# A change to a kernel

A Trainium2 kernel in raw Bass. Each change is traced through the code before it is run; then its result is given, and at the end why.

## The inputs

From the reference program:

~~~python
D_MODEL = 1024
BATCH = 1
SEQ = 256
DEPTH = 1
CHUNK = 64
N_PREV_CHUNKS = 8
BAND = N_PREV_CHUNKS + 1
D_MIX = D_MODEL
HEAD_DIM = 64
ATTN_WIDTH = D_MIX // 2
N_ATTN_HEADS = ATTN_WIDTH // HEAD_DIM
CONV_WIDTH = D_MIX // 4
CONV_K = 3
POOL_WIDTH = D_MIX - ATTN_WIDTH - CONV_WIDTH
POOL_WINDOWS = (2, 4, 8, 16)
N_POOL_GROUPS = len(POOL_WINDOWS)
POOL_GROUP = POOL_WIDTH // N_POOL_GROUPS
REL_CLIP = 128
D_IN = 3 * ATTN_WIDTH + 3 * CONV_WIDTH + POOL_WIDTH
D_FF = 4 * D_MODEL
EPS = 1e-6
NEG_INF = -1e30
DEPTH_2 = 2
MEM_DIM = D_MODEL // 4
MEM_HEADS = MEM_DIM // HEAD_DIM
MEM_LEN = 256
FOX_DIM = D_MODEL - MEM_DIM
FOX_HEADS = FOX_DIM // HEAD_DIM
CONV_DIM = D_MODEL - MEM_DIM
CONV_WIDTH_2 = 31
Q_BLOCK = 128
D_FF_2 = ((8 * D_MODEL // 3 + 127) // 128) * 128
N_EXPERTS = 8
TOP_K = 2
EXPERT_FF = 7 * D_MODEL // 2
EXPERT_BLOCK = 128
N_FOX = (DEPTH_2 + 1) // 2
N_CONV = DEPTH_2 // 2
NEG_INF_2 = -1e30
_drawn_inputs = setup_inputs
def setup_inputs(seed=0):
    out = dict(first_inputs(seed))
    for name, value in second_inputs(seed + 1).items():
        if name != "x":
            out[name + "_2"] = value
    return out
def setup_inputs(seed=0):
    import zlib
    import numpy as np
    out = dict(_drawn_inputs(seed))
    spreads = {}
    factors = {'q_norm_g': 6.065,
     'k_norm_g': 6.351,
     'rel_bias': 5.111,
     'norm_mix_2': 8.0,
     'norm_mem_2': 8.0,
     'norm_ffn_2': 5.003,
     'g_mq_2': 8.0,
     'g_mk_2': 8.0,
     'fox_g_q_2': 8.0,
     'fox_g_k_2': 8.0,
     'conv_b_in_2': 8.0,
     'conv_dw_b_2': 31.204,
     'conv_ln_g_2': 41.022,
     'conv_ln_b_2': 64.0}
    for name, (base, spread) in spreads.items():
        noise = np.random.default_rng([zlib.crc32(name.encode()), seed]).standard_normal(out[name].shape)
        drawn = base * np.exp(spread * noise) if base else spread * noise
        out[name] = __import__('jax').numpy.asarray(drawn.astype(out[name].dtype))
    for name, factor in factors.items():
        out[name] = (out[name] * factor).astype(out[name].dtype)
    return out
~~~

## The kernel

This version passes the check below. Parts that the changes do not touch are left out, as marked.

~~~python
from collections import namedtuple
from contextlib import ExitStack
import concourse.bass as bass
from concourse import mybir
F32 = mybir.dt.float32
F32R = mybir.dt.float32r
I32 = mybir.dt.int32
U32 = mybir.dt.uint32
ALU = mybir.AluOpType
ACT = mybir.ActivationFunctionType
AX_X = mybir.AxisListType.X
P = 128
D = 1024
KT = D // P
S = 256
NB = S // P
HD = 64
# ... lines 18 to 22 left out
FOX_HEADS = 12
MEM_HEADS = 4
CONV_K = 3
# ... lines 26 to 33 stand in the diff
MOE_GRANULES = 6 * MOE_CHUNKS
MOE_TSTEPS = 3 + MOE_CHUNKS
AHEAD = 3
PICKG_CHUNK, GATHER_CHUNK = 3, MOE_CHUNKS - 1
NORM1, NORM2, NMEM0, NMIX0, NFFN0, NMEM1, NMIX1, NFFN1 = range(8)
# ... lines 39 to 45 stand in the diff
REL_LEN = 2 * 255 + 1
def bcast(ap, n):
    return bass.AP(ap.tensor, ap.offset, [*[list(d) for d in ap.ap], [0, n]])
def a_at(buf, name, kt, n=1):
    i = (A_STAGES.index(name) * KT + kt) % A_TILES
    return buf[:, i:i + n, :]
def plan():
    at, n = {}, dict(g=0, t=0, j=0)
    kinds = []
    def stage(name, g=0, t="", j=0):
        at[name] = dict(n)
        n["g"] += g
        n["t"] += len(t)
        kinds.extend(t)
        n["j"] += j
# ... lines 61 to 81 left out
    stage("fq1", t="aa")
    stage("pv1", t="bbbbbb")
    stage("out1", g=4, j=2)
    stage("nffn0", t="bbbb")
    stage("ff1", g=34, t="b" * (11 + len(MEM_CHUNKS)))
# ... lines 87 to 95 stand in the diff
    return at, "".join(kinds)
def block_kernel(nc, a, out):
    at, tkinds = plan()
    is_out_job = [False] * at["moe"]["j"]
    for name in ("out0", "out1", "out2"):
        for k in range(2):
            is_out_job[at[name]["j"] + k] = True
    stream = []
    def rows(w, r0, kts, c0, n):
        return w[r0:r0 + kts * P, c0:c0 + n].rearrange("(t p) n -> p t n", p=P)
    def project(w, c0, n):
        for half in range(2):
            stream.append(([(rows(w, half * 512, 4, c0, n), 0, 4)], 4, n))
    def project_out(w, order):
        for half in range(2):
            tiles = order[4 * half:4 * half + 4]
# ... lines 112 to 116 left out
    conv_in, conv_out = a["conv_w_in_2"][0], a["conv_w_out_2"][0]
    kv = a["w_mem_kv_2"]
    eg, eu, ed = a["moe_w_gate_2"][0], a["moe_w_up_2"][0], a["moe_w_down_2"][0]
    FF0_CHUNKS = w1.shape[1] // 512
    FF1_CHUNKS = fg.shape[1] // 256
# ... lines 122 to 128 stand in the diff
    for c in range(FF0_CHUNKS + 1):
        if c < FF0_CHUNKS:
            project(w1, c * 512, 512)
        else:
            stream.append(([(rows(kv[0], 0, 4, 0, 512), 0, 4)], 4, 512))
# ... lines 134 to 137 left out
    for c0, n in FOX_JOBS:
        project(fox_in, c0, n)
    project_out(fox_out, MIX_ORDER[1])
    for c in range(FF1_CHUNKS + 1):
        if c < FF1_CHUNKS:
            for half in range(2):
                stream.append(([(rows(w, half * 512, 4, c * 256, 256), None, u) for u, w in enumerate((fg, fu))], 4, 512))
        else:
            stream.append(([(rows(kv[1], 0, 4, 0, 512), 0, 4)], 4, 512))
        if c >= 1:
# ... lines 148 to 154 stand in the diff
    raw_count, seen = [], [0] * NRAW
    for g, (parts, _, _) in enumerate(stream):
        seen[g % NRAW] += 16 * len(parts)
        raw_count.append(seen[g % NRAW])
# ... lines 159 to 162 left out
    with ctx:
        def sb(name, shape, dt=F32, stack=ctx):
            return stack.enter_context(nc.sbuf_tensor(name, shape, dt))
        def sem(name):
            return ctx.enter_context(nc.semaphore(name))
# ... lines 168 to 172 left out
        a_hi = sb("a_hi", [P, A_TILES, S], F32R)
        a_lo = sb("a_lo", [P, A_TILES, S], F32R)
        ident = sb("ident", [P, P])
# ... lines 176 to 184 left out
        eps = sb("eps", [P, 1])
        sb("pad1", [P, 104])
        mixers = ExitStack()
        scratch = sb("scratch", [P, D], stack=mixers)
        qT = sb("qT", [P, 8, S], stack=mixers)
        kT = sb("kT", [P, 8, S], stack=mixers)
# ... lines 191 to 202 stand in the diff
        rel_row = sb("rel_row", [REL_HEADS, REL_LEN + 1], stack=layer)
        gbT, gcT = qT[:, 4:6, :], qT[:, 6:8, :]
        hiT, mT = kT[:, 4:6, :], kT[:, 6:8, :]
        pool_w = sb("pool_w", [P, 2, P], stack=layer)
        zT = sb("zT", [P, 2, S + 2], stack=layer)
# ... lines 208 to 214 left out
        layer = ExitStack()
# ... lines 216 to 219 left out
        fb = sb("fb", [P, FOX_HEADS], stack=layer)
        lf = sb("lf", [P, 4, NB, FOX_HEADS], stack=layer)
        cT = sb("cT", [FOX_HEADS, S], stack=layer)
        layer.close()
        layer = ExitStack()
# ... lines 225 to 239 stand in the diff
        layer.close()
        mixers.close()
# ... lines 242 to 278 left out
        gates = sb("gates", [P, NB, 2 * N_EXPERTS], stack=moes)
# ... lines 280 to 283 left out
        bank = [ctx.enter_context(nc.psum_tensor(f"bank{i}", [P, 512], F32)) for i in range(8)]
# ... lines 285 to 289 left out
        hi_made, lo_made, w_used = sem("hi_made"), sem("lo_made"), sem("w_used")
        start_in, mem_in, const_in, early_in, l1_in, l2_in, moe_in = (
            sem(n) for n in ("start_in", "mem_in", "const_in", "early_in", "l1_in", "l2_in", "moe_in"))
        rel_in, rel_ext, rel_out, rel_band, rel_back = (
            sem(n) for n in ("rel_in", "rel_ext", "rel_out", "rel_band", "rel_back"))
        pool_zero = sem("pool_zero")
        ss_made, rstd_made = sem("ss_made"), sem("rstd_made")
        kv_act, kv_dve = sem("kv_act"), sem("kv_dve")
        t_psum, t_act, t_dve = sem("t_psum"), sem("t_act"), sem("t_dve")
        j_act, j_dve, x_upd = sem("j_act"), sem("j_dve"), sem("x_upd")
        sq_made, qss_made, qroot_made, qk_made = (sem(n) for n in ("sq_made", "qss_made", "qroot_made", "qk_made"))
        s_psum, s_sb, s_max, s_exp = sem("s_psum"), sem("s_sb"), sem("s_max"), sem("s_exp")
        p_made, p_psum, p_sb, o_first = sem("p_made"), sem("p_psum"), sem("p_sb"), sem("o_first")
        y_made, m_made, pool_psum, cp_hi, cp_lo = (sem(n) for n in ("y_made", "m_made", "pool_psum", "cp_hi", "cp_lo"))
        edges_zero = sem("edges_zero")
# ... lines 305 to 311 stand in the diff
        z_made, zhi_made, zlo_made, gap_made, router_hi_made, router_lo_made, r_sb, rt_psum, r_psum, g_exp, ch_made, rk_psum, items_made = (
            sem(n) for n in ("z_made", "zhi_made", "zlo_made", "gap_made", "router_hi_made", "router_lo_made", "r_sb", "rt_psum", "r_psum", "g_exp", "ch_made", "rk_psum", "items_made"))
        pickg_zero, pickg_made, pick_made, y_act, y_dve, sc_psum = sem("pickg_zero"), sem("pickg_made"), sem("pick_made"), sem("y_act"), sem("y_dve"), sem("sc_psum")
        act_own, dve_own, pool_own = sem("act_own"), sem("dve_own"), sem("pool_own")
        out_done = sem("out_done")
# ... lines 317 to 320 left out
        def act_steps(t):
            return sum(k in "ab" for k in tkinds[:t + 1])
        def dve_steps(t):
            return sum(k in "bd" for k in tkinds[:t + 1])
        CHUNK_STEP = {c: c - 1 + (c >= PICKG_CHUNK) + 2 * (c > GATHER_CHUNK) for c in range(1, MOE_CHUNKS + 1)}
        PICKG_STEP, GATHER_STEP = PICKG_CHUNK - 1, GATHER_CHUNK + 1
        TA, TD, TM = act_steps(len(tkinds)), dve_steps(len(tkinds)), len(tkinds)
        def plain_jobs(j):
            return sum(not o for o in is_out_job[:j + 1])
        LOADS = dict(
            const=[(hcol[0:HD, :], a["g_heads"]),
                   (hcol[HD:P, :], a["g_heads"]), (negtri[:], a["c_negtri"]), (iota[:], a["c_iota"]),
                   (masks[:], a["c_masks"][:, :, 0, 0:P])],
# ... lines 334 to 346 stand in the diff
        PAIRS += [Pair(None, 6 + p, kvm1, 256 + p * P, None, N1MQ, 2 * p, "mix1", p, at[("pvm1a", "pvm1b")[p]]["t"])
# ... lines 348 to 354 stand in the diff
        def root_at(pair, half, b):
            c = b * NORM_HEADS[pair.root] + pair.root_col + half
            return hroot[:, pair.root, c:c + 1]
# ... lines 358 to 363 left out
        MQ1, MQ2 = 3 * FOXW + FOX_HEADS, 1536
        memq, memk = qT[:, 6:8, :], kT[:, 6:8, :]
# ... lines 366 to 423 left out
        def _(pool):
            pool.memset(pool_w[:], 0.0).then_inc(pool_zero, 1)
            own = [1]
            pool.memset(mhalf[:], -0.5).then_inc(pool_own, 1)
            def roots(mean, sums, count, width, done):
                own[0] += 1
                pool.tensor_scalar(mean, sums, 1.0 / count, EPS, ALU.mult, ALU.add).then_inc(pool_own, 1)
                pool.wait_ge(pool_own, own[0])
                pool.tensor_tensor(done, mean, mhalf[:, 0:width], ALU.pow)\
                    .then_inc(rstd_made if count == D else qroot_made, 1)
            def norm(n):
                pool.wait_ge(ss_made, 2 * (n + 1))
                roots(ms[:, n, :], ss[:, n, :], D, NB, rstd[:, n, :])
# ... lines 437 to 443 stand in the diff
                pool.wait_ge(pool_own, own[0])
            def pool_window(n):
# ... lines 446 to 456 left out
            pool.wait_ge(early_in, 16 * (len(LOADS["early"]) + 4))
# ... lines 458 to 488 left out
        def _(pe):
            def t_bank(t):
                if t >= 2:
                    if tkinds[t - 2] in "bd":
                        pe.wait_ge(t_dve, dve_steps(t - 2))
                    else:
                        pe.wait_ge(t_act, act_steps(t - 2))
                return bank[6 + t % 2]
            def tstep(t, sources):
                b = t_bank(t)
                for k, src in enumerate(sources):
                    mm = pe.transpose(b[:, k * P:(k + 1) * P], src, ident[:])
                mm.then_inc(t_psum, 1)
            def parts3(outs, hi, lo, wh, wl, start, stop):
                for o, h, l in zip(outs, wh, wl):
                    pe.matmul(o, hi, h, start=start, stop=False)
                    pe.matmul(o, hi, l, start=False, stop=False)
# ... lines 506 to 514 stand in the diff
                    wl = w_lo[:, slot, kk * n:(kk + 1) * n]
# ... lines 516 to 522 stand in the diff
                    wh = [w_hi[:, slot, kk * D + h * 512:kk * D + (h + 1) * 512] for h in range(2)]
                    wl = [w_lo[:, slot, kk * D + h * 512:kk * D + (h + 1) * 512] for h in range(2)]
                    for b, o in enumerate(outs):
                        mm = parts3(o, lhs(0, kt0 + kk, b), lhs(1, kt0 + kk, b), wh, wl,
                                    first and kk == 0, last and kk == 1)
                mm.then_inc(w_used, 1)
            def a_tile(name):
                return lambda part, kt, b: a_at((a_hi, a_lo)[part], name, kt)[:, 0, b * P:(b + 1) * P]
# ... lines 531 to 535 left out
            def x_t(name, half):
                norm_t(name, half, x, x_upd, at_x[name] - 2 + 2 * half)
            def norm_ready(name, half):
                pe.wait_ge(t_dve, dve_steps(at[name]["t"] + 2 * half + 1))
            def copied(j):
                pe.wait_ge(j_act, plain_jobs(j))
                pe.wait_ge(j_dve, plain_jobs(j))
            def job_half(j, g, n, name, half, middle=None):
                outs = [bank[JOB_BANK[j] + b][:, 0:n] for b in range(NB)]
                before = [i for i in range(j) if JOB_BANK.get(i) == JOB_BANK[j]]
                if half == 0 and before:
                    copied(before[-1])
                pe.wait_ge(lo_made, g + half + 1)
                across(g + half, n, a_tile(name), 4 * half, outs, half == 0, half == 1, middle)
            def out_jobs(stage, mixed, name, fill):
                g = at[stage]["g"]
                for i in range(4):
                    half, k = i // 2, i % 2
                    outs = [bank[2 - 2 * k + b][:] for b in range(NB)]
                    pe.wait_ge(lo_made, g + i + 1)
                    def middle(kk):
                        fill(i, kk)
                        if i == 3 and kk == 2:
                            x_t(name, 0)
                    across(g + i, 512, a_tile(mixed), 4 * half, outs, half == 0, half == 1, middle)
# ... lines 561 to 576 left out
            def cols_t(t, src, cols):
                tstep(t, [src[:, b, c:c + P] for c in cols for b in range(NB)])
# ... lines 579 to 730 left out
                def middle(kk):
                    if kk == 2:
                        copied(j1 + 3 + 2 * n)
                        three_t(at[("fq0", "fq1")[n]]["t"], 384 * n)
# ... lines 735 to 808 left out
            for c in range(FF1_CHUNKS + 1):
# ... lines 810 to 824 left out
                if c < FF1_CHUNKS:
                    pe.wait_ge(lo_made, g + 1)
# ... lines 827 to 830 left out
                if c >= 1:
                    pe.wait_ge(t_dve, dve_steps(t - 1))
                    if c == 1:
                        pe.wait_ge(x_upd, at_x["ff1"])
                    pe.wait_ge(lo_made, g + 1)
# ... lines 836 to 902 stand in the diff
                    x_t("nffn1", 1)
                norm_ready("nffn1", half)
                for kt in range(4 * half, 4 * half + 4):
                    hi, lo = (a_at(part, "nffn1", kt)[:, 0, :] for part in (a_hi, a_lo))
                    for n, (w, tile) in enumerate(((router_hi, hi), (router_lo, hi), (router_hi, lo))):
                        mm = pe.matmul(bank[4][0:N_EXPERTS, 0:S], w[:, kt, :], tile,
                                       start=kt == 0 and n == 0, stop=kt == KT - 1 and n == 2)
            mm.then_inc(r_psum, 1)
            pe.wait_ge(r_sb, 1)
            for b in range(NB):
                mm = pe.transpose(bank[5][:, b * N_EXPERTS:(b + 1) * N_EXPERTS], logit_t[:, b * P:(b + 1) * P],
                                  ident[0:N_EXPERTS, 0:N_EXPERTS])
            mm.then_inc(rt_psum, 1)
# ... lines 916 to 920 left out
            for s in range(NB):
                mm = pe.matmul(bank[4][:, 16:24], negtri[:, 0, P:S], chosen[:, s, :], start=s == 0, stop=s == 1)
# ... lines 923 to 926 left out
            def gather(k, dst):
                for kk in range(4):
                    kt = 4 * k + kk
                    for b in range(NB):
                        for part in (z_hi, z_lo):
                            mm = pe.matmul(dst[:, kk * P:(kk + 1) * P], part[:, b, kt * P:(kt + 1) * P], pick[:, b, :],
# ... lines 933 to 947 left out
            with pe.Fori(0, items) as i:
# ... lines 949 to 952 left out
                def chunk_t(c):
                    pe.wait_ge(h_made, i * MOE_CHUNKS + (HM + c))
                    t_free(CHUNK_STEP[c])
                    for kt in range(4):
                        mm = pe.transpose(bank[6 + (TM + CHUNK_STEP[c]) % 2][:, kt * P:(kt + 1) * P],
# ... lines 958 to 1006 left out
        def _(act):
# ... lines 1008 to 1010 left out
            def chained(ins):
                own[0] += 1
                ins.then_inc(act_own, 1)
                act.wait_ge(act_own, own[0])
# ... lines 1015 to 1020 left out
            def hi_to(g):
                while done[0] <= min(g, NG + AHEAD - 1):
                    hi(done[0])
                    done[0] += 1
# ... lines 1025 to 1070 left out
            def copy_out(j, g_end, dst, n):
                act.wait_ge(w_used, g_end + 1)
                act.activation(dst, bank[JOB_BANK[j]][:, 0:dst.shape[-1]], ACT.Copy, scale=rstd[:, n, 0:1]).then_inc(j_act, 1)
# ... lines 1074 to 1102 left out
            def square_heads(src, c0, nh, ready):
                copied(ready)
                if squared[0] >= 1:
                    act.wait_ge(qss_made, squared[0])
                squared[0] += 1
                act.activation(scratch[:, 0:NB * nh * HD].rearrange("p (b c) -> p b c", b=NB), src[:, :, c0:c0 + nh * HD], ACT.Square)\
                    .then_inc(sq_made, 1)
            def copied(j):
                if j is not None:
                    act.wait_ge(j_act, plain_jobs(j))
                    act.wait_ge(j_dve, plain_jobs(j))
            def t_copy(t, dst, gain=None):
                act.wait_ge(t_psum, t + 1)
                k = dst.shape[1]
                src = bank[6 + t % 2][:, 0:k * S].rearrange("p (k s) -> p k s", k=k)
                if gain is None:
                    act.activation(dst, src, ACT.Copy).then_inc(t_act, 1)
                else:
                    act.activation(dst, src, ACT.Copy, scale=hcol[:, gain:gain + 1]).then_inc(t_act, 1)
# ... lines 1122 to 1304 left out
            for c in range(FF1_CHUNKS + 1):
                first = g + (0 if c == 0 else 2 + 3 * (c - 1))
# ... lines 1307 to 1314 left out
                if c < FF1_CHUNKS:
                    hi_to(first + 3)
                    act.wait_ge(w_used, first + 2)
                    for b in range(NB):
                        act.activation(f_sb[:, c % 2, b, 256:512], bank[4 + b][:, 0:256], ACT.Silu,
                                       scale=rstd[:, NFFN0, b:b + 1]).then_inc(silu_made, 1)
# ... lines 1321 to 1381 stand in the diff
            act.wait_ge(moe_in, 16 * len(LOADS["moe"]))
            act.activation(router_hi[:], router[:], ACT.Copy).then_inc(router_hi_made, 1)
            out_norm("out2", "nffn1", NFFN1)
            act.wait_ge(rstd_made, NFFN1 + 1)
            act.wait_ge(z_made, 2 * NB)
            for b in range(NB):
                act.activation(z_hi[:, b, :], zrow[:, b, :], ACT.Copy, scale=rstd[:, NFFN1, b:b + 1]).then_inc(zhi_made, 1)
# ... lines 1389 to 1391 left out
            def xg_hi_out(k, src):
                act.activation(xg_hi[:, 4 * k:4 * k + 4, :], src[:].rearrange("p (k s) -> p k s", k=4), ACT.Copy)\
                    .then_inc(t_act, 1)
# ... lines 1395 to 1444 left out
        def _(dve):
            own = [0]
            done = [0]
            def chained(ins):
                own[0] += 1
                ins.then_inc(dve_own, 1)
                dve.wait_ge(dve_own, own[0])
# ... lines 1452 to 1456 left out
            def lo_to(g):
                while done[0] <= min(g, NG + AHEAD - 1):
                    lo(done[0])
                    done[0] += 1
            def t_lo(t, dst, hi_part, scales=(1.0, 1.0)):
# ... lines 1462 to 1466 left out
                else:
                    for k in range(2):
                        ins = dve.scalar_tensor_tensor(dst[:, k, :], src[:, k * S:(k + 1) * S], scales[k],
# ... lines 1470 to 1482 left out
            def copy_out(j, g_end, dst, n):
                dve.wait_ge(w_used, g_end + 1)
                dve.tensor_scalar(dst, bank[JOB_BANK[j] + 1][:, 0:dst.shape[-1]], rstd[:, n, 1:2], None, ALU.mult)\
                    .then_inc(j_dve, 1)
# ... lines 1487 to 1514 left out
            def sum_heads(q):
                nh = NORM_HEADS[q]
                dve.wait_ge(sq_made, q + 1)
                dve.tensor_reduce(hsum[:, q, 0:NB * nh], scratch[:, 0:NB * nh * HD].rearrange("p (h d) -> p h d", d=HD), AX_X, ALU.add)\
                    .then_inc(qss_made, 1)
            def scale_heads(q, src, c0):
                nh = NORM_HEADS[q]
                dve.wait_ge(qroot_made, q + 1)
                for b in range(NB):
                    v = src[:, b, c0:c0 + nh * HD].rearrange("p (h d) -> p h d", d=HD)
                    ins = dve.tensor_tensor(v, v, bcast(hroot[:, q, b * nh:(b + 1) * nh], HD), ALU.mult)
                ins.then_inc(qk_made, 1)
# ... lines 1527 to 1634 left out
            for k in range(2):
                ins = dve.scalar_tensor_tensor(a_at(a_lo, "mix0", 6 + k)[:, 0, :], bank[4][:, k * S:(k + 1) * S], pscale[:, k:k + 1],
# ... lines 1637 to 1661 left out
            for b in range(NB):
                ins = dve.tensor_tensor(lf[:, 0, b, :], proj1[:, b, 3 * FOXW:3 * FOXW + FOX_HEADS], fb[:], ALU.add)
# ... lines 1664 to 1726 left out
            for c in range(FF1_CHUNKS + 1):
                first = g + (0 if c == 0 else 2 + 3 * (c - 1))
# ... lines 1729 to 1733 left out
                if c < FF1_CHUNKS:
                    lo_to(first + 3)
                    for b in range(NB):
                        dve.wait_ge(silu_made, 2 * c + b + 1)
                        dve.scalar_tensor_tensor(f_sb[:, c % 2, b, 0:256], bank[4 + b][:, 256:512],
                                                 rstd[:, NFFN0, b:b + 1], f_sb[:, c % 2, b, 256:512],
                                                 ALU.mult, ALU.mult).then_inc(h_made, 1)
# ... lines 1741 to 1813 stand in the diff
            dve.wait_ge(r_psum, 1)
            dve.tensor_copy(logit_t[:], bank[4][0:N_EXPERTS, 0:S]).then_inc(r_sb, 1)
            dve.wait_ge(rt_psum, 1)
            chained(dve.tensor_copy(logit[:], bank[5][:, 0:NB * N_EXPERTS].rearrange("p (b e) -> p b e", b=NB)))
# ... lines 1818 to 1854 left out
            def y_out():
                for half in range(2):
                    cols = slice(half * 512, (half + 1) * 512)
                    ins = dve.scalar_tensor_tensor(y_lo[:, cols], bank[half][:], slot_gate[:], y_hi[:, cols].bitcast(F32),
# ... lines 1859 to 1954 left out
        conv_dw_2=np.ascontiguousarray(cols(v["conv_dw_2"][0], CONV_TILES).transpose(0, 2, 1)),
# ... lines 1956 to 1980 left out
~~~

## The check

Each version is built for the chip and then run in the instruction-level simulator with its race detector on. The run must end, and the outputs must be finite and agree with the reference within bounds. A version can fail by a data race, a semaphore race, a deadlock, NaN or inf, wrong values, a read of memory that it has not written, or a refusal by the build. The simulator fills memory that was never written with NaN and refuses most reads of bytes that still belong to an earlier tile.

## Change 1, to the kernel above

~~~diff
--- before.py
+++ after.py
@@ -26,8 +26,10 @@
 POOL_WINDOWS = (2, 4, 8, 16)
 DW_K = 31
 CONV_TILES = 6
-PE_TAPS = 16
-N_DIAG = 12
+PE_TAPS = 20
+TAP_PAIRS = PE_TAPS // 2
+DIAG_PAIRS = 12
+TAP_BANK = (2, 4, 0, 2, 0, 4)
 N_EXPERTS = 8
 EXPERT_FF = 3584
 MOE_CHUNKS = EXPERT_FF // 512
@@ -39,7 +41,7 @@
 A_STAGES = ("norm1", "mix0", "norm2", "nmix0", "mix1", "nffn0", "nmix1", "mix2", "nffn1")
 A_TILES = 12
 MEM_CHUNKS = range(2, 6)
-MIX_ORDER = ((0, 1, 2, 3, 4, 5, 6, 7), (6, 7, 0, 1, 2, 3, 4, 5), (0, 1, 2, 3, 4, 5, 6, 7))
+MIX_ORDER = ((0, 1, 2, 3, 4, 5, 6, 7), (6, 7, 0, 1, 2, 3, 4, 5), (6, 7, 0, 1, 2, 3, 4, 5))
 N0K, N0Q, N1MK, N1MQ, N1K0, N1Q0, N1K1, N1Q1, N2MK, N2MQ = range(10)
 NORM_HEADS = (8, 8, 4, 4, 6, 6, 6, 6, 4, 4)
 GQ0, GK0, GFQ, GFK, GMQ0, GMK0, GMQ1, GMK1 = range(8)
@@ -87,9 +89,13 @@
     stage("mem1", g=1)
     stage("nmix1", t="bbbb")
     stage("in2", g=8, j=4)
-    stage("glu", t="adadad")
-    stage("qk2", t="aa")
-    stage("pv2", t="bb")
+    stage("mk2", t="a")
+    stage("glu0", t="ad")
+    stage("mq2", t="a")
+    stage("glu1", t="ad")
+    stage("pvm2a", t="b")
+    stage("pvm2b", t="b")
+    stage("glu2", t="ad")
     stage("out2", g=4, j=2)
     stage("nffn1", t="bbbb")
     stage("moe")
@@ -122,7 +128,7 @@
     FOXW = FOX_HEADS * HD
     IN0_JOBS = [(c0, 512) for c0 in (512, 0, 1024, 2048, 1536)]
     FOX_JOBS = [(3 * FOXW, FOX_HEADS), (3 * FOXW + FOX_HEADS, 256)] + [(c * 384, 384) for c in (2, 0, 3, 1, 4, 5)]
-    CONV_JOBS = [(0, 512), (512, 512), (1024, 512), (1536, 256)]
+    CONV_JOBS = [(0, 512), (1536, 256), (512, 512), (1024, 512)]
     for c0, n in IN0_JOBS:
         project(w_in, c0, n)
     project_out(w_out, MIX_ORDER[0])
@@ -148,7 +154,11 @@
             stream.append(([(rows(fd, (c - 1) * 256, 2, 0, D), 0, 2)], 2, D))
     stream.append(([(rows(kv[1], 512, 4, 0, 512), 0, 4)], 4, 512))
     for c0, n in CONV_JOBS:
-        project(conv_in, c0, n)
+        if n == 256:
+            project(conv_in, c0, n)
+            continue
+        for half in range(2):
+            stream.append(([(rows(conv_in, half * 512, 4, u * CONV_TILES * P + c0 // 2, 256), None, u) for u in range(2)], 4, 512))
     project_out(conv_out, MIX_ORDER[2])
     NG = len(stream)
     assert NG == at["moe"]["g"] and MOE_GRANULES % NRAW == 0 and MOE_GRANULES % NSPLIT == 0
@@ -191,12 +201,12 @@
         e = sb("e", [P, 2, 2, NB, S], stack=mixers)
         pT = sb("pT", [P, 3, 2, NB * S], stack=mixers)
         hsum = sb("hsum", [P, 10, NB * 8], stack=mixers)
-        hmean = sb("hmean", [P, 10, NB * 8], stack=mixers)
         hroot = sb("hroot", [P, 10, NB * 8], stack=mixers)
         rawmax = sb("rawmax", [P, 2, 2, NB], stack=mixers)
         nmax = sb("nmax", [P, 2, 2, NB], stack=mixers)
         psumr = sb("psumr", [P, 2, 2, NB], stack=mixers)
         rinv = sb("rinv", [P, 2, 2, NB], stack=mixers)
+        sb("pad2", [P, 32], stack=mixers)
         layer = ExitStack()
         proj0 = sb("proj0", [P, NB, 2560], stack=layer)
         relT = sb("relT", [P, REL_HEADS, 384], stack=layer)
@@ -225,15 +235,18 @@
         proj2 = sb("proj2", [P, NB, 1792], stack=layer)
         sig = qT[:, 0:2, :]
         glu = sb("glu", [P, CONV_TILES, S + DW_K - 1], stack=layer)
-        sb("pad4", [P, 72], stack=layer)
+        glu_x = sb("glu_x", [P, CONV_TILES, S + DW_K - 1], stack=layer)
+        sb("pad4", [P, 16], stack=layer)
         kvm2 = sb("kvm2", [P, NB, 512], stack=layer)
         dwy = sb("dwy", [P, CONV_TILES, S], stack=layer)
         dwq = sb("dwq", [P, CONV_TILES, S], stack=layer)
-        diag = dwq[:].rearrange("p k s -> p (k s)").rearrange("p (n c) -> p n c", c=P)
-        stat = sb("stat", [P, 3, S], stack=layer)
+        diag = dwq[:].rearrange("p k s -> p (k s)").rearrange("p (n c) -> p n c", c=HD)
+        stat = sb("stat", [P, 2, S], stack=layer)
         onesm = sb("onesm", [P, P], stack=layer)
+        ident2 = sb("ident2", [P, HD], stack=layer)
         cb_in = sb("cb_in", [P, 2 * CONV_TILES], stack=layer)
         dw = sb("dw", [P, CONV_TILES, DW_K], stack=layer)
+        dw_x = sb("dw_x", [P, CONV_TILES, DW_K], stack=layer)
         dwb = sb("dwb", [P, CONV_TILES], stack=layer)
         lng = sb("lng", [P, CONV_TILES], stack=layer)
         lnb = sb("lnb", [P, CONV_TILES], stack=layer)
@@ -305,7 +318,8 @@
         f_made, silu_made, h_made = sem("f_made"), sem("silu_made"), sem("h_made")
         lf_x, lf_ln, lf_made, c_psum, c_sb, c_out, dec_in, dec_masked = (
             sem(n) for n in ("lf_x", "lf_ln", "lf_made", "c_psum", "c_sb", "c_out", "dec_in", "dec_masked"))
-        diag_made, tap_used, dw_acc = sem("diag_made"), sem("tap_used"), sem("dw_acc")
+        diag_made, dw_acc, glu_x_in = sem("diag_made"), sem("dw_acc"), sem("glu_x_in")
+        tap_used = [sem(f"tap_used{i}") for i in range(4)]
         mu_psum, cent_made, sqc_made, var_psum, sd_made, ln_made, silu2 = (
             sem(n) for n in ("mu_psum", "cent_made", "sqc_made", "var_psum", "sd_made", "ln_made", "silu2"))
         ln_hi, ln_lo = sem("ln_hi"), sem("ln_lo")
@@ -334,13 +348,14 @@
             early=[(invcnt[:], a["c_invcnt"]), (cw[:], a["conv_w"]), (pscale[:], a["pool_scale"])],
             l1=[(fb[:], bass.AP(a["fox_b_f_2"].tensor, 0, [[0, P], [1, FOX_HEADS]]))],
             l2=[(cb_in[:], a["conv_b_in_2"]), (dw[:], a["conv_dw_2"]), (dwb[:], a["conv_dw_b_2"]),
+                (dw_x[0:HD], a["conv_dw_2"][HD:P]), (dw_x[HD:P], a["conv_dw_2"][0:HD]),
                 (lng[:], a["conv_ln_g_2"]), (lnb[:], a["conv_ln_b_2"])],
             moe=[(router[:], a["moe_router_2"][0].rearrange("(t p) e -> p t e", p=P)),
                  (gain_b[:], bass.AP(a["norm_ffn_2"].tensor, D, [[0, P], [1, D]]))],
         )
         JOB_BANK = {at["in0"]["j"] + k: b for k, b in enumerate((0, 2, 0, 0, 0))}
         JOB_BANK.update({at["in1"]["j"] + k: b for k, b in enumerate((0, 2, 0, 0, 0, 0, 0, 0))})
-        JOB_BANK.update({at["in2"]["j"] + k: b for k, b in enumerate((0, 2, 0, 2))})
+        JOB_BANK.update({at["in2"]["j"] + k: b for k, b in enumerate((0, 2, 0, 0))})
         Pair = namedtuple("Pair", "kind tile v vcol table root root_col dst slot t")
         PAIRS = [Pair(0, p, proj0, 1024 + p * P, 2 * p, N0Q, 2 * p, "mix0", p, at[("pv0a", "pv0b")[p // 2]]["t"] + p % 2)
                  for p in range(4)]
@@ -348,7 +363,8 @@
                   for p in range(2)]
         PAIRS += [Pair(1, p, proj1, 2 * FOXW + p * P, 2 * p, (N1Q0, N1Q1)[p // 3], 2 * (p % 3), "mix1", 2 + p, at["pv1"]["t"] + p)
                   for p in range(6)]
-        PAIRS += [Pair(None, 6 + p, kvm2, 256 + p * P, None, N2MQ, 2 * p, "mix2", 6 + p, at["pv2"]["t"] + p) for p in range(2)]
+        PAIRS += [Pair(None, 6 + p, kvm2, 256 + p * P, None, N2MQ, 2 * p, "mix2", p, at[("pvm2a", "pvm2b")[p]]["t"])
+                  for p in range(2)]
         MEM1, FOX, MEM2 = 4, 6, 12
         def adds(h):
             return 4 * sum(pair.kind is not None for pair in PAIRS[:h])
@@ -437,7 +453,7 @@
             def heads_norm(q):
                 n = NB * NORM_HEADS[q]
                 pool.wait_ge(qss_made, q + 1)
-                roots(hmean[:, q, 0:n], hsum[:, q, 0:n], HD, n, hroot[:, q, 0:n])
+                roots(hsum[:, q, 0:n], hsum[:, q, 0:n], HD, n, hroot[:, q, 0:n])
             def chained(ins):
                 own[0] += 1
                 ins.then_inc(pool_own, 1)
@@ -506,9 +522,9 @@
                 for o, h in zip(outs, wh):
                     mm = pe.matmul(o, lo, h, start=False, stop=stop)
                 return mm
-            def across(g, n, lhs, kt0, outs, first, last, middle=None):
+            def across(g, n, lhs, kt0, outs, first, last, middle=None, tiles=range(4)):
                 slot = g % NSPLIT
-                for kk in range(4):
+                for kk in tiles:
                     if middle is not None:
                         middle(kk)
                     wh = w_hi[:, slot, kk * n:(kk + 1) * n]
@@ -516,7 +532,8 @@
                     for b, o in enumerate(outs):
                         mm = parts3([o], lhs(0, kt0 + kk, b), lhs(1, kt0 + kk, b), [wh], [wl],
                                     first and kk == 0, last and kk == 3)
-                mm.then_inc(w_used, 1)
+                if 3 in tiles:
+                    mm.then_inc(w_used, 1)
             def down(g, lhs, kt0, outs, first, last):
                 slot = g % NSPLIT
                 for kk in range(2):
@@ -836,67 +853,96 @@
                     down(g, f_tile((c - 1) % 2), 0, accs, c == 1, c == FF1_CHUNKS)
                     g += 1
             mem_job("mem1", "nmix1")
-            for k in range(2 * len(CONV_JOBS)):
+            g2, j2 = at["in2"]["g"], at["in2"]["j"]
+            def in2(k, middle=None):
                 if k in (0, 1):
                     norm_ready("nmix1", k)
-                job_half(at["in2"]["j"] + k // 2, at["in2"]["g"] + k - k % 2, CONV_JOBS[k // 2][1], "nmix1", k % 2)
-            t = at["glu"]["t"]
-            copied(at["in2"]["j"] + 3)
-            for k in range(3):
-                cols_t(t + 2 * k, proj2, [768 + 256 * k, 768 + 256 * k + P])
-                cols_t(t + 2 * k + 1, proj2, [256 * k, 256 * k + P])
+                job_half(j2 + k // 2, g2 + k - k % 2, CONV_JOBS[k // 2][1], "nmix1", k % 2, middle)
+            def glu_t(p):
+                copied(j2 + (0, 2, 3)[p])
+                t = at[f"glu{p}"]["t"]
+                cols_t(t, proj2, [512 * p + 256, 512 * p + 256 + P])
+                cols_t(t + 1, proj2, [512 * p, 512 * p + P])
+            def mq2_t(kk):
+                if kk == 2:
+                    copied(j2 + 1)
+                    cols_t(at["mq2"]["t"], proj2, [MQ2, MQ2 + P])
+            def taps(k):
+                pe.wait_ge(glu_x_in, 32 * (k // 2 + 1))
+                ba, bb = bank[TAP_BANK[k]], bank[TAP_BANK[k] + 1]
+                for i in range(TAP_PAIRS):
+                    m = k * TAP_PAIRS + i
+                    pe.wait_ge(diag_made, 2 * m + 2)
+                    for n, (w, u, r, c, b) in enumerate(((0, glu, 0, 0, ba), (0, glu, HD, HD, bb),
+                                                         (1, glu_x, 0, HD, ba), (1, glu_x, HD, 0, bb))):
+                        tap = 2 * i + w
+                        mm = pe.matmul(b[c:c + HD, 0:S], diag[r:r + HD, 2 * (m % DIAG_PAIRS) + w, :], u[r:r + HD, k, tap:tap + S],
+                                       start=i == 0, stop=i == TAP_PAIRS - 1)
+                        mm.then_inc(tap_used[n], 1)
+            def channel_mean(k):
+                pe.wait_ge(dw_acc, k + 1)
+                return pe.matmul(bank[6][:, 0:S], onesm[:], dwy[:, k, :], start=k == 0, stop=k == CONV_TILES - 1)
+            def out2_part(c, half, tiles):
+                i = 2 * half + c
+                outs = [bank[2 - 2 * c + b][:] for b in range(NB)]
+                g = at["out2"]["g"] + i
+                pe.wait_ge(lo_made, g + 1)
+                def middle(kk):
+                    if half == 0 and kk < 2:
+                        pe.wait_ge(t_dve, dve_steps(PAIRS[MEM2 + kk].t))
+                    else:
+                        pe.wait_ge(ln_lo, 4 * half + kk - 2 + 1)
+                    if i == 3 and kk == 2:
+                        x_t("nffn1", 0)
+                across(g, 512, a_tile("mix2"), 4 * half, outs, half == 0, half == 1, middle, tiles)
+            in2(0)
+            in2(1)
             pe.wait_ge(qk_made, 5)
-            t = at["qk2"]["t"]
-            cols_t(t, proj2, [MQ2, MQ2 + P])
-            cols_t(t + 1, kvm2, [0, P])
-            pe.wait_ge(t_act, act_steps(t + 1))
-            def taps(k):
-                if k >= 2:
-                    pe.wait_ge(dw_acc, k - 1)
-                for i in range(PE_TAPS):
-                    pe.wait_ge(diag_made, k * PE_TAPS + i + 1)
-                    mm = pe.matmul(bank[k % 2][:, 0:S], diag[:, (k * PE_TAPS + i) % N_DIAG, :], glu[:, k, i:i + S],
-                                   start=i == 0, stop=i == PE_TAPS - 1)
-                    mm.then_inc(tap_used, 1)
-                means = {4: (0, 1, 2), 5: (3,)}.get(k, ())
-                if k == 4:
-                    pe.wait_ge(s_exp, 4 * len(PAIRS))
-                for done in means:
-                    channel_mean(done)
-            def channel_mean(k):
-                return pe.matmul(bank[2][:, 0:S], onesm[:], dwy[:, k, :], start=k == 0, stop=k == CONV_TILES - 1)
-            pe.wait_ge(t_dve, dve_steps(at["glu"]["t"] + 5))
+            cols_t(at["mk2"]["t"], kvm2, [0, P])
+            in2(2)
+            glu_t(0)
+            in2(3)
+            in2(4, mq2_t)
+            pe.wait_ge(t_act, act_steps(at["mq2"]["t"]))
             scores(MEM2)
-            taps(0)
+            in2(5)
             scores(MEM2 + 1)
             probs_t(MEM2)
-            taps(1)
+            in2(6, lambda kk: glu_t(1) if kk == 2 else None)
             values(MEM2)
             probs_t(MEM2 + 1)
+            in2(7)
+            values(MEM2 + 1)
+            glu_t(2)
+            pe.wait_ge(s_exp, 4 * len(PAIRS))
+            taps(0)
+            pe.wait_ge(p_sb, 2 * len(PAIRS))
+            taps(1)
             taps(2)
-            values(MEM2 + 1)
-            for k in range(3, CONV_TILES):
-                taps(k)
-            pe.wait_ge(dw_acc, CONV_TILES)
+            pe.wait_ge(dw_acc, 1)
+            taps(3)
+            pe.wait_ge(t_dve, dve_steps(at["glu2"]["t"] + 1))
+            pe.wait_ge(t_dve, dve_steps(at["pvm2b"]["t"]))
+            channel_mean(0)
+            channel_mean(1)
+            channel_mean(2)
+            taps(4)
+            channel_mean(3)
+            taps(5)
+            out2_part(0, 0, (0,))
             for k in range(4, CONV_TILES):
                 mm = channel_mean(k)
             mm.then_inc(mu_psum, 1)
+            out2_part(0, 0, (1,))
+            out2_part(1, 0, (0, 1))
             for k in range(CONV_TILES):
                 pe.wait_ge(sqc_made, k + 1)
-                mm = pe.matmul(bank[3][:, 0:S], onesm[:], dwq[:, k, :], start=k == 0, stop=k == CONV_TILES - 1)
+                mm = pe.matmul(bank[7][:, 0:S], onesm[:], dwq[:, k, :], start=k == 0, stop=k == CONV_TILES - 1)
             mm.then_inc(var_psum, 1)
-            def fill_out2(i, kk):
-                if i == 0 and kk % 2 == 0:
-                    pe.wait_ge(ln_lo, kk // 2 + 1)
-                if i == 0 and kk == 0:
-                    pe.wait_ge(dw_acc, CONV_TILES)
-                    pe.wait_ge(cent_made, CONV_TILES)
-                    pe.wait_ge(sd_made, 1)
-                if i == 2 and kk == 0:
-                    pe.wait_ge(ln_lo, 3)
-                if i == 2 and kk == 2:
-                    pe.wait_ge(t_dve, dve_steps(PAIRS[MEM2 + 1].t))
-            out_jobs("out2", "mix2", "nffn1", fill_out2)
+            out2_part(0, 0, (2, 3))
+            out2_part(1, 0, (2, 3))
+            out2_part(0, 1, range(4))
+            out2_part(1, 1, range(4))
             pe.wait_ge(router_lo_made, 1)
             for half in range(2):
                 if half == 1:
@@ -1321,61 +1367,84 @@
             mem_out("mem1", "nmix1", NMIX1, NMEM1, kvm2[:, 0, :])
             for dst, src in LOADS["l2"]:
                 act.dma_start(dst, src).then_inc(l2_in, 16)
-            for k, (c0, n) in enumerate(CONV_JOBS):
-                g_end = at["in2"]["g"] + 2 * k + 1
-                hi_to(g_end + 2)
-                copy_out(at["in2"]["j"] + k, g_end, proj2[:, 0, c0:c0 + n], NMIX1)
-                if k == 1:
-                    act.wait_ge(kv_act, 2)
-                    act.wait_ge(kv_dve, 2)
-                    square_heads(kvm2, 0, MEM_HEADS, None)
-            square_heads(proj2, MQ2, MEM_HEADS, at["in2"]["j"] + 3)
-            t = at["glu"]["t"]
+            g, j = at["in2"]["g"], at["in2"]["j"]
+            def out_in2(k):
+                c0, n = CONV_JOBS[k]
+                copy_out(j + k, g + 2 * k + 1, proj2[:, 0, c0:c0 + n], NMIX1)
+            def gates(p):
+                t = at[f"glu{p}"]["t"]
+                act.wait_ge(t_psum, t + 1)
+                if p >= 1:
+                    act.wait_ge(t_dve, dve_steps(at[f"glu{p - 1}"]["t"] + 1))
+                for m in range(2):
+                    ch = CONV_TILES + 2 * p + m
+                    ins = act.activation(sig[:, m, :], bank[6 + t % 2][:, m * S:(m + 1) * S], ACT.Sigmoid, bias=cb_in[:, ch:ch + 1])
+                ins.then_inc(t_act, 1)
+            def crossed(p):
+                act.wait_ge(t_dve, dve_steps(at[f"glu{p}"]["t"] + 1))
+                for r in (0, HD):
+                    act.dma_start(glu_x[r:r + HD, 2 * p:2 * p + 2, DW_K - 1:], glu[HD - r:P - r, 2 * p:2 * p + 2, DW_K - 1:])\
+                        .then_inc(glu_x_in, 16)
+            def diagonals(first, last):
+                for m in range(first, last):
+                    k, i = divmod(m, TAP_PAIRS)
+                    if m >= DIAG_PAIRS and (m % 2 == 0 or m == first):
+                        for n in range(4):
+                            act.wait_ge(tap_used[n], m - m % 2 - DIAG_PAIRS + 2)
+                    for w, taps in enumerate((dw, dw_x)):
+                        act.activation(diag[:, 2 * (m % DIAG_PAIRS) + w, :], ident2[:], ACT.Copy,
+                                       scale=taps[:, k, 2 * i + w:2 * i + w + 1]).then_inc(diag_made, 1)
+            act.wait_ge(kv_act, 2)
+            act.wait_ge(kv_dve, 2)
+            square_heads(kvm2, 0, MEM_HEADS, None)
+            for r in (0, HD):
+                ins = act.activation(ident2[r:r + HD, :], ident[r:r + HD, r:r + HD], ACT.Copy)
+            chained(ins)
+            hi_to(g + 3)
+            out_in2(0)
+            t_copy(at["mk2"]["t"], memk[:], GMK1)
+            hi_to(g + 4)
             act.wait_ge(l2_in, 16 * len(LOADS["l2"]))
-            for k in range(3):
-                act.wait_ge(t_psum, t + 2 * k + 1)
-                if k >= 1:
-                    act.wait_ge(t_dve, dve_steps(t + 2 * k - 1))
-                for m in range(2):
-                    ch = CONV_TILES + 2 * k + m
-                    ins = act.activation(sig[:, m, :], bank[6 + (t + 2 * k) % 2][:, m * S:(m + 1) * S], ACT.Sigmoid,
-                                         bias=cb_in[:, ch:ch + 1])
-                ins.then_inc(t_act, 1)
-            t = at["qk2"]["t"]
-            t_copy(t, memq[:], GMQ1)
-            t_copy(t + 1, memk[:], GMK1)
-            def diagonals(k):
-                for i in range(PE_TAPS):
-                    n = k * PE_TAPS + i
-                    if n >= N_DIAG:
-                        act.wait_ge(tap_used, n - N_DIAG + 1)
-                    act.activation(diag[:, n % N_DIAG, :], ident[:], ACT.Copy, scale=dw[:, k, i:i + 1]).then_inc(diag_made, 1)
-            act.wait_ge(w_used, at["out2"]["g"])
-            diagonals(0)
+            gates(0)
+            hi_to(g + 5)
+            crossed(0)
+            out_in2(1)
+            square_heads(proj2, MQ2, MEM_HEADS, j + 1)
+            hi_to(g + 6)
+            t_copy(at["mq2"]["t"], memq[:], GMQ1)
             exps(MEM2)
-            diagonals(1)
+            hi_to(g + 7)
+            out_in2(2)
             probs_copy(MEM2)
             exps(MEM2 + 1)
+            hi_to(g + 8)
+            gates(1)
             mixed_hi(MEM2)
-            diagonals(2)
             probs_copy(MEM2 + 1)
-            diagonals(3)
+            crossed(1)
+            hi_to(g + 9)
+            diagonals(0, 6)
+            out_in2(3)
             mixed_hi(MEM2 + 1)
-            diagonals(4)
-            hi_to(at["out2"]["g"] + 2)
-            diagonals(CONV_TILES - 1)
+            gates(2)
+            diagonals(6, 12)
+            crossed(2)
+            diagonals(12, 20)
+            hi_to(g + 10)
+            diagonals(20, CONV_TILES * TAP_PAIRS)
+            for n in range(4):
+                act.wait_ge(tap_used[n], CONV_TILES * TAP_PAIRS)
             for k in range(CONV_TILES):
                 act.wait_ge(cent_made, k + 1)
                 act.activation(dwq[:, k, :], dwy[:, k, :], ACT.Square).then_inc(sqc_made, 1)
             act.wait_ge(var_psum, 1)
-            act.activation(stat[:, 1, :], bank[3][:, 0:S], ACT.Sqrt, bias=eps[:]).then_inc(sd_made, 1)
+            act.activation(stat[:, 0, :], bank[7][:, 0:S], ACT.Sqrt, bias=eps[:]).then_inc(sd_made, 1)
             for k in range(CONV_TILES):
                 act.wait_ge(ln_made, k + 1)
                 act.activation(dwq[:, k, :], dwy[:, k, :], ACT.Silu, scale=lng[:, k:k + 1], bias=lnb[:, k:k + 1])\
                     .then_inc(silu2, 1)
-                if k % 2 == 1:
-                    act.wait_ge(silu2, k + 1)
-                    act.activation(a_at(a_hi, "mix2", k - 1, 2), dwq[:, k - 1:k + 1, :], ACT.Copy).then_inc(ln_hi, 1)
+                act.wait_ge(silu2, k + 1)
+                act.activation(a_at(a_hi, "mix2", 2 + k)[:, 0, :], dwq[:, k, :], ACT.Copy).then_inc(ln_hi, 1)
             act.wait_ge(w_used, at["out2"]["g"] + 1)
             for dst, src in LOADS["moe"]:
                 act.dma_start(dst, src).then_inc(moe_in, 16)
@@ -1741,73 +1810,96 @@
                 else:
                     lo_to(first + 1)
             add_acc("mem1", "nmix1", NMIX1, NMEM1, kvm2[:, 1, :])
-            for k, (c0, n) in enumerate(CONV_JOBS):
-                g_end = at["in2"]["g"] + 2 * k + 1
-                lo_to(g_end + 2)
-                copy_out(at["in2"]["j"] + k, g_end, proj2[:, 1, c0:c0 + n], NMIX1)
-                if k == 1:
-                    sum_heads(N2MK)
-                if k == 2:
-                    scale_heads(N2MK, kvm2, 0)
-            dve.wait_ge(l2_in, 16 * len(LOADS["l2"]))
-            chained(dve.memset(glu[:, :, 0:DW_K - 1], 0.0))
-            chained(dve.memset(onesm[:], 1.0 / (CONV_TILES * P)))
-            sum_heads(N2MQ)
-            t = at["glu"]["t"]
-            for k in range(3):
-                dve.wait_ge(t_act, act_steps(t + 2 * k))
-                dve.wait_ge(t_psum, t + 2 * k + 2)
+            g, j = at["in2"]["g"], at["in2"]["j"]
+            def out_in2(k):
+                c0, n = CONV_JOBS[k]
+                copy_out(j + k, g + 2 * k + 1, proj2[:, 1, c0:c0 + n], NMIX1)
+            def gated(p):
+                t = at[f"glu{p}"]["t"]
+                dve.wait_ge(t_act, act_steps(t))
+                dve.wait_ge(t_psum, t + 2)
                 for m in range(2):
-                    ch = 2 * k + m
-                    ins = dve.scalar_tensor_tensor(glu[:, ch, DW_K - 1:], bank[6 + (t + 2 * k + 1) % 2][:, m * S:(m + 1) * S],
+                    ch = 2 * p + m
+                    ins = dve.scalar_tensor_tensor(glu[:, ch, DW_K - 1:], bank[6 + (t + 1) % 2][:, m * S:(m + 1) * S],
                                                    cb_in[:, ch:ch + 1], sig[:, m, :], ALU.add, ALU.mult)
                 ins.then_inc(t_dve, 1)
-            dve.wait_ge(t_dve, dve_steps(t + 5))
+            def other_taps(p, first, last):
+                for i in range(PE_TAPS + first, PE_TAPS + last):
+                    for k in (2 * p, 2 * p + 1):
+                        u, y = glu[:, k, i:i + S], dwy[:, k, :]
+                        if i == PE_TAPS:
+                            ins = dve.tensor_scalar(y, u, dw[:, k, i:i + 1], dwb[:, k:k + 1], ALU.mult, ALU.add)
+                        else:
+                            dve.wait_ge(dve_own, own[0] - 1)
+                            ins = dve.scalar_tensor_tensor(y, u, dw[:, k, i:i + 1], y, ALU.mult, ALU.add)
+                        own[0] += 1
+                        ins.then_inc(dve_own, 1)
             def add_taps(k):
-                return dve.tensor_tensor(dwy[:, k, :], dwy[:, k, :], bank[k % 2][:, 0:S], ALU.add)
-            def other_taps(k):
-                for i in range(PE_TAPS, DW_K):
-                    u, y = glu[:, k, i:i + S], (dwy[:, k, :], stat[:, 0, :])[(i - PE_TAPS) % 2]
-                    if i == PE_TAPS:
-                        ins = dve.tensor_scalar(y, u, dw[:, k, i:i + 1], dwb[:, k:k + 1], ALU.mult, ALU.add)
-                    elif i == PE_TAPS + 1:
-                        ins = dve.tensor_scalar(y, u, dw[:, k, i:i + 1], None, ALU.mult)
-                    else:
-                        dve.wait_ge(dve_own, own[0] - 1)
-                        ins = dve.scalar_tensor_tensor(y, u, dw[:, k, i:i + 1], y, ALU.mult, ALU.add)
-                    own[0] += 1
-                    ins.then_inc(dve_own, 1)
                 dve.wait_ge(dve_own, own[0])
-                chained(dve.tensor_tensor(dwy[:, k, :], dwy[:, k, :], stat[:, 0, :], ALU.add))
-                if k >= 1:
-                    dve.wait_ge(tap_used, k * PE_TAPS)
-                    add_taps(k - 1).then_inc(dw_acc, 1)
+                for n in range(4):
+                    dve.wait_ge(tap_used[n], (k + 1) * TAP_PAIRS)
+                y = dwy[:, k, :]
+                chained(dve.tensor_tensor(y, y, bank[TAP_BANK[k]][:, 0:S], ALU.add))
+                dve.tensor_tensor(y, y, bank[TAP_BANK[k] + 1][:, 0:S], ALU.add).then_inc(dw_acc, 1)
+            def ln_low(k):
+                dve.wait_ge(ln_hi, k + 1)
+                dve.tensor_tensor(a_at(a_lo, "mix2", 2 + k)[:, 0, :], dwq[:, k, :], a_at(a_hi, "mix2", 2 + k)[:, 0, :].bitcast(F32),
+                                  ALU.subtract).then_inc(ln_lo, 1)
+            N = DW_K - PE_TAPS
+            sum_heads(N2MK)
+            chained(dve.memset(glu[:, :, 0:DW_K - 1], 0.0))
+            chained(dve.memset(glu_x[:, :, 0:DW_K - 1], 0.0))
+            chained(dve.memset(onesm[:], 1.0 / (CONV_TILES * P)))
+            lo_to(g + 3)
+            scale_heads(N2MK, kvm2, 0)
+            out_in2(0)
+            lo_to(g + 4)
+            dve.wait_ge(l2_in, 16 * len(LOADS["l2"]))
+            gated(0)
+            dve.wait_ge(t_dve, dve_steps(at["glu0"]["t"] + 1))
+            other_taps(0, 0, 2)
+            out_in2(1)
+            sum_heads(N2MQ)
+            lo_to(g + 5)
+            other_taps(0, 2, 5)
             maxima(MEM2)
-            other_taps(0)
+            lo_to(g + 6)
             probs(MEM2)
+            out_in2(2)
             maxima(MEM2 + 1)
-            other_taps(1)
+            lo_to(g + 7)
             probs(MEM2 + 1)
+            gated(1)
             mixed_lo(MEM2)
-            other_taps(2)
+            other_taps(0, 5, N)
+            lo_to(g + 8)
+            out_in2(3)
             mixed_lo(MEM2 + 1)
-            for k in range(3, CONV_TILES):
-                other_taps(k)
-            dve.wait_ge(tap_used, CONV_TILES * PE_TAPS)
-            add_taps(CONV_TILES - 1).then_inc(dw_acc, 1)
+            gated(2)
+            lo_to(g + 9)
+            dve.wait_ge(t_dve, dve_steps(at["glu2"]["t"] + 1))
+            other_taps(1, 0, 7)
+            add_taps(0)
+            add_taps(1)
+            other_taps(1, 7, N)
+            add_taps(2)
+            other_taps(2, 0, 6)
+            add_taps(3)
+            lo_to(g + 10)
+            other_taps(2, 6, N)
+            add_taps(4)
+            add_taps(5)
             dve.wait_ge(mu_psum, 1)
             for k in range(CONV_TILES):
-                dve.tensor_tensor(dwy[:, k, :], dwy[:, k, :], bank[2][:, 0:S], ALU.subtract).then_inc(cent_made, 1)
-            lo_to(at["out2"]["g"] + 2)
+                dve.tensor_tensor(dwy[:, k, :], dwy[:, k, :], bank[6][:, 0:S], ALU.subtract).then_inc(cent_made, 1)
             dve.wait_ge(sd_made, 1)
-            chained(dve.reciprocal(stat[:, 2, :], stat[:, 1, :]))
+            chained(dve.reciprocal(stat[:, 1, :], stat[:, 0, :]))
             dve.wait_ge(cent_made, CONV_TILES)
             for k in range(CONV_TILES):
-                dve.tensor_tensor(dwy[:, k, :], dwy[:, k, :], stat[:, 2, :], ALU.mult).then_inc(ln_made, 1)
-            for k in range(0, CONV_TILES, 2):
-                dve.wait_ge(ln_hi, k // 2 + 1)
-                dve.tensor_tensor(a_at(a_lo, "mix2", k, 2), dwq[:, k:k + 2, :], a_at(a_hi, "mix2", k, 2).bitcast(F32),
-                                  ALU.subtract).then_inc(ln_lo, 1)
+                dve.tensor_tensor(dwy[:, k, :], dwy[:, k, :], stat[:, 1, :], ALU.mult).then_inc(ln_made, 1)
+                if k >= 1:
+                    ln_low(k - 1)
+            ln_low(CONV_TILES - 1)
             dve.wait_ge(router_hi_made, 1)
             dve.tensor_tensor(router_lo[:], router[:], router_hi[:].bitcast(F32), ALU.subtract).then_inc(router_lo_made, 1)
             add_out("out2", "nffn1", NFFN1)
~~~

### Trace

1. Hunks in order.
 - Constants: `PE_TAPS` 20, ten tap pairs, `DIAG_PAIRS` 12, `TAP_BANK`.
 - `MIX_ORDER[2]` puts memory tiles first.
 - `plan` interleaves mk2, glu0, mq2, glu1, pvm2a, pvm2b, glu2.
 - `CONV_JOBS` and the stream pack value and gate columns together.
 - SBUF: `hmean` goes; `pad2`, `glu_x`, `ident2`, `dw_x` come; `pad4` and `stat` shrink; `diag` becomes 64 columns wide.
 - Semaphores: `glu_x_in` and four `tap_used`.
 - `l2` gains two loads; `JOB_BANK` puts in2 jobs in banks 0, 2, 0, 0; `PAIRS` uses mix2 slots 0 and 1.
 - Pool roots work in place on `hsum`; `across` gets `tiles`.
 - The PE, ACT and DVE conv sections are rewritten; means use bank 6 and variance bank 7.

2. Does the packed projection give the right columns? For `c0=512`, `u*CONV_TILES*P + c0//2` gives columns 256..511 and 1024..1279. They land at proj2 512..767 and 768..1023. `glu_t(1)` transposes 768 and 896 as gates, then 512 and 640 as values. The bias index `CONV_TILES + 2*p + m` is 8, 9. These agree.

3. Are the mixed tiles in order? `a_at` for mix2 starts at 56 % 12 = 8, so memory pairs 0 and 1 sit in slots 8 and 9. nmix1 starts at 48 % 12 = 0 and covers slots 0..7, still read by `in2(6)` and `in2(7)`. There is no overlap. Conv tile k goes to `2 + k`: slots 10, 11, 0..3, written only after in2. The order (6,7,0..5) matches.

4. Do the 64-wide taps compute the convolution? n=0 and n=2 read rows 0..63 and write bank `ba`, partitions 0..63 and 64..127. n=1 and n=3 read rows 64..127 and write `bb`. The row tiles have separate banks, which the Trainium skill's PSUM page requires of concurrent row tiles. n=2 takes `glu_x` rows 0..63, which are glu 64..127, with `dw_x[0:HD]` from host rows 64..127, and outputs to 64..127 for odd taps. n=0 supplies no odd tap there; n=1 supplies the even ones. `ba + bb` holds all 20 taps. Start at i=0 covers separate quadrants. The values close.

5. Is `diag` reused safely? It has 1536 / 64 = 24 blocks, two per pair. For m=12, ACT waits for each `tap_used[n]` >= 2; for m=19 it relies on m=18's wait of 8; for m=58, 48. Each covers pairs m-12 and the next. `sqc` overwrites dwq only after all four reach 60. PE waits for `diag_made` 2, 22 and 120 at m=0, 10 and 59. These close.

6. Do tap and output banks collide? taps(0) uses 2,3 after `copied(j2 + 3)` and the `s_exp` wait; taps(1) uses 4,5 after `p_sb`; taps(2) uses 0,1. taps(3) returns to 2,3 after `dw_acc` 1. taps(4) needs `dw_acc` 3, given by `channel_mean(2)`. taps(5) needs 2, already met. `out2_part(0,...)` in 2,3 needs 4, from `channel_mean(3)`; part 1 in 0,1 needs 5, met by `channel_mean(5)`. Banks 6 and 7 are freed by glu2's `t_dve`, and later `x_t` follows `ln_lo`, hence `cent_made` and `sd_made`.

7. Could the engines wait in a cycle? PE `in2(4)` needs the job 1 copy inside its middle. ACT gives it after `gates(0)` and `crossed(0)`; DVE after `gated(0)`; both need only `glu_t(0)`, which PE has issued. `in2(6)` needs job 2, copied by ACT after `exps(MEM2 + 1)`'s predecessor `exps(MEM2)`, and by DVE after `probs(MEM2)`; neither needs `in2(6)`. `gates(1)` needs the transposes inside `in2(6)`, whose granule g+6 is split by then. `diagonals(12, 20)` needs at most 8 taps while PE has 12 pairs; taps(3) needs `add_taps(0)`, which needs taps(0) only. No cycle shows, though slot-wait bodies are left out.

8. Are DVE dependencies held? `other_taps` alternates two channels and waits for `own[0] - 1`, so the preceding write of that channel is done. `add_taps` waits for all own counts and chains its first add. `ln_low(k-1)` follows `ln_hi`. The glu pads and `glu_x` pads are chained memsets before any gated write. These are ordered.

9. Does the in-place `hsum` root lose data? `pool.wait_ge(pool_own, own[0])` stands between the two steps, and each q has its own row. That closes. The removed wait on `w_used` at out2 was already implied by the old fourth copy; the new diagonals follow `out_in2(2)`, far past the feed-forward. Exact aliases of the shifted buffers cannot be formed from the printed lines. `def gates(p)` shadows the tensor `gates` in the ACT body; any other uses there are left out.

10. Who tells PE that `glu_x` has landed? `crossed(p)` issues two DMAs, each `.then_inc(glu_x_in, 16)`, so six DMAs share one semaphore. PE waits for `32 * (k // 2 + 1)`: 32 for taps 0 and 1, 64 for 2 and 3, 96 for 4 and 5. Only 96 is the full total. Is p=0 finished before p=1 is issued? ACT's `crossed(1)` waits for `t_dve` of glu1 only. Nobody waits for `glu_x_in` on ACT or DVE.

11. Could PE's first wait come before `crossed(1)` in order, which would separate them? PE reaches taps(0) after `glu_t(2)` and after `s_exp` of all pairs, and `crossed(1)` is not held back by taps(0). ACT even runs `diagonals(0, 6)`, which taps(0) needs, after `crossed(1)`. So the p=1 pair may be in flight together with the p=0 pair at the wait for 32.

12. Does the shared ACT queue order them? The DMA page of the Trainium skill states that completion is not FIFO per issuing engine, and that two DMAs in flight sharing a semaphore can fill each other's count. Thus 32 may come from 16 of p=0 and 16 of p=1, or wholly from p=1, with a p=0 half not landed. The `gates(1)`/`crossed(1)` chain contains no transitive wait on p=0's transfer either. The same holds for 64 against p=2: `crossed(2)` waits for `t_dve` of glu2, with p=1 unconfirmed. By contrast `l2_in` waits for its full total, and the weight granules keep a count per raw slot.

13. The conv arithmetic, banks, diagonals and visible wait graph close. The standing fault is `glu_x_in`: partial waits of 32 and 64 that different DMAs can meet. It is structural on every schedule; stale `glu_x` bytes would be its consequence. The forecast is a semaphore race reported at PE's `glu_x_in` wait, with doubt only over whether transfers of one queue are taken as ordered by the detector.

Verdict before the run: it fails with a semaphore race (chance of passing: 27 in 100).

### Result

The version failed with a semaphore race.

~~~text
SemaphoreRace: PE (I-4658) waits for semaphore $165 glu_x_in >= 32, which can be met by Activation (I-6978) (incremented it to 16), Activation (I-6979) (incremented it to 32) and also by Activation (I-7037) (incremented it to 48), Activation (I-7038) (incremented it to 64): on hardware the wait may pass after either.
~~~

## Trying a fix

Steps 10 to 12 found it: I-6978 and I-6979 fit the two copies of `crossed(0)`, I-7037 and I-7038 those of `crossed(1)`. The repair must confirm one pair landed before issuing the next; a wait in `crossed` covers both 32 and 64 without more semaphores.

~~~diff
--- before.py
+++ after.py
@@ -1383,4 +1383,6 @@
             def crossed(p):
                 act.wait_ge(t_dve, dve_steps(at[f"glu{p}"]["t"] + 1))
+                if p >= 1:
+                    act.wait_ge(glu_x_in, 32 * p)
                 for r in (0, HD):
                     act.dma_start(glu_x[r:r + HD, 2 * p:2 * p + 2, DW_K - 1:], glu[HD - r:P - r, 2 * p:2 * p + 2, DW_K - 1:])\
~~~

`crossed(1)` now issues after count 32 and `crossed(2)` after 64, so later increments are ordered after every increment that PE's waits count. The new waits depend only on copies already issued, hence they add no cycle and no space. The remaining risk is a second fault hidden behind this one, in the rewritten taps, bank reuse or shifted buffers whose neighbouring lines are left out. Chance of passing: 77 in 100.

The patched version passed the check.

The pass confirms that the wait in `crossed` removes the race at both partial totals; the patched version was not run on a chip. It is a cure: each pair's increments now come after those counted before. It gives up the overlap of one pair's transfer with the next, and ACT's later work waits for the landing too. One semaphore per pair, as `tap_used` is a list, would avoid that, so it is too strict to say that the repair "must confirm one pair landed before issuing the next".

## Why change 1 failed

Completion is not FIFO per issuing engine, by the DMA page of the Trainium skill, so issue order on ACT separates no counts. Of DMA increments like these, one that a wait did not count is safe only when it is ordered after the wait or after the counted increments. Before the change there was no `glu_x`: the taps read `glu` behind `t_dve`. A chip could be harmed too: PE could read `glu_x` rows that have not landed.

The trace in hindsight. The forecast was right. Steps 10 to 12 decided it.

Two claims in step 7 are false, without effect on the verdict. "both need only `glu_t(0)`": the job 1 copies also wait for `w_used` at g + 4, which `in2(3)` supplies, and for `l2_in` ahead of `gates(0)` and `gated(0)`. "which needs taps(0) only": `add_taps(0)` also waits for `dve_own` and follows `gated(2)` and `other_taps(1, 0, 7)` on DVE. PE issues `in2(3)` and `glu_t(2)` earlier, so no cycle arises.

The pass of the patched version agrees with the conclusions of steps 2 to 9 under the check. Step 7's left-out slot waits and step 9's possible uses of the `gates` tensor and aliases rested on unseen lines. The doubt in step 13 is settled: for this wait the detector does not take the increments of one queue's transfers as ordered.

To carry over. When a change issues several DMAs over time on one semaphore and a reader waits for a partial total, check that the later DMAs are issued only after the earlier ones are known to have landed, or after the reader's wait. Issue order on one queue does not show this.
